# A change to a kernel

A Trainium2 kernel in Tile. Each change is traced through the code before it is run; then its result is given, and at the end why.

## The inputs

From the reference program:

~~~python
D_MODEL = 2048
BATCH = 1
SEQ = 256
DEPTH = 2
GRID_W = 64
CTX_LEN = 256
GLA_HEADS = 4
GLA_DK = 256
GLA_DV = 256
GLA_KEY_W = GLA_HEADS * GLA_DK
GLA_VAL_W = GLA_HEADS * GLA_DV
GLA_GATE_RANK = 16
GLA_TAU = 16.0
GLA_CHUNK = 64
CONV_W = D_MODEL // 2
CONV_K = 3
POOL_W = D_MODEL
POOL_WINDOWS = (2, 4, 8, 16)
POOL_GROUP = POOL_W // len(POOL_WINDOWS)
E_SIZES = (GLA_KEY_W, GLA_VAL_W, GLA_GATE_RANK, GLA_GATE_RANK, GLA_KEY_W, GLA_VAL_W,
           CONV_W, CONV_W, CONV_W, CONV_W)
E_IN = sum(E_SIZES)
E_STATE_COLS = GLA_KEY_W + GLA_VAL_W + 2 * GLA_GATE_RANK
E_MIX = GLA_VAL_W + CONV_W
O_IN = 2 * POOL_W
LN_EPS = 1e-5
kernel_name = 'hybrid_gla_shortconv_pool_deepnorm_prefix'
_drawn_inputs = setup_inputs
def setup_inputs(seed: int = 0) -> dict:
    key = jax.random.key(seed)
    ks = jax.random.split(key, 20)
    ne = (DEPTH + 1) // 2
    no = DEPTH // 2
    beta = (8.0 * DEPTH) ** -0.25
    def nrm(k, shape, s):
        return jax.random.normal(k, shape, jnp.float32) * s
    return {
        'x': nrm(ks[0], (BATCH, SEQ, D_MODEL), 1.0),
        'c': nrm(ks[1], (BATCH, D_MODEL), 1.0),
        'ctx': nrm(ks[2], (BATCH, CTX_LEN, D_MODEL), 1.0),
        'c_ctx': nrm(ks[3], (D_MODEL,), 1.0),
        'w_ada': nrm(ks[4], (DEPTH, D_MODEL, 3 * D_MODEL), 0.5 * D_MODEL ** -0.5),
        'b_ada': nrm(ks[5], (DEPTH, 3 * D_MODEL), 0.02),
        'ln_g': 1.0 + nrm(ks[6], (DEPTH, D_MODEL), 0.02),
        'ln_b': nrm(ks[7], (DEPTH, D_MODEL), 0.02),
        'w_in_e': nrm(ks[8], (ne, D_MODEL, E_IN), D_MODEL ** -0.5),
        'w_gate_f': nrm(ks[9], (ne, GLA_GATE_RANK, GLA_KEY_W), GLA_GATE_RANK ** -0.5),
        'b_gate_f': nrm(ks[10], (ne, GLA_KEY_W), 0.1),
        'w_gate_b': nrm(ks[11], (ne, GLA_GATE_RANK, GLA_KEY_W), GLA_GATE_RANK ** -0.5),
        'b_gate_b': nrm(ks[12], (ne, GLA_KEY_W), 0.1),
        'gla_norm_w': 1.0 + nrm(ks[13], (ne, GLA_DV), 0.02),
        'conv_w': nrm(ks[14], (ne, CONV_K, CONV_W), CONV_K ** -0.5),
        'w_out_e': nrm(ks[15], (ne, E_MIX, D_MODEL), beta * E_MIX ** -0.5),
        'w_in_o': nrm(ks[16], (no, D_MODEL, O_IN), D_MODEL ** -0.5),
        'w_pool': nrm(ks[17], (no, len(POOL_WINDOWS), POOL_GROUP, POOL_GROUP), POOL_GROUP ** -0.5),
        'pool_scale': 1.0 + nrm(ks[18], (no, POOL_W), 0.02),
        'w_out_o': nrm(ks[19], (no, POOL_W, D_MODEL), beta * POOL_W ** -0.5),
    }
def setup_inputs(seed=0):
    import zlib
    import numpy as np
    out = dict(_drawn_inputs(seed))
    spreads = {}
    factors = {'ctx': 6.51,
     'c_ctx': 8.0,
     'b_ada': 6.833,
     'w_gate_f': 8.0,
     'b_gate_f': 8.0,
     'w_gate_b': 8.0,
     'b_gate_b': 8.0,
     'gla_norm_w': 48.163,
     'pool_scale': 49.293}
    for name, (base, spread) in spreads.items():
        noise = np.random.default_rng([zlib.crc32(name.encode()), seed]).standard_normal(out[name].shape)
        drawn = base * np.exp(spread * noise) if base else spread * noise
        out[name] = jnp.asarray(drawn.astype(out[name].dtype))
    for name, factor in factors.items():
        out[name] = (out[name] * factor).astype(out[name].dtype)
    return out
~~~

## The kernel

This version passes the check below. Parts that the changes do not touch are left out, as marked.

~~~python
import math
from contextlib import ExitStack, contextmanager
import concourse.bass as bass
import concourse.tile as tile
from concourse import mybir
from concourse.masks import make_identity
from concourse._compat import with_exitstack
F32 = mybir.dt.float32
F32R = mybir.dt.float32r
I32 = mybir.dt.int32
AF = mybir.ActivationFunctionType
ALU = mybir.AluOpType
AX = mybir.AxisListType
PSUM = bass.MemoryType.PSUM
P = 128
D = 2048
KT = D // P
SEQ = 256
NSLOT = 31
TAU = 16.0
EPS = 1e-5
ALPHA = math.sqrt(2.0)
ADA_V = 3
ADA_SLOT = None
ADA_PE = ((), ())
HALVES = True
UF_ACT = 1
KRAW = False
GW_AT = 12
ADA_0 = {}
ADA_ORDER = "cgh"
ADA_O = 1
ADA_PRIO = 0
ADA_C = 0.8
ADA_X = 0.4
ADA_1 = 0.55
LA_LOAD = 2
FILLS = {2: [(0, 0, 2)], 4: [(0, 2, 2)], 6: [(0, 4, 2)], 8: [(0, 6, 2)]}
FILL_PRIO = 0
SPLIT_PRIO = 300
SPLIT_PRIO0 = 0
XC_PRIO = 0
SPLIT_0 = 2
ADA_ENG = ("v", "v", "v", "v")
WIDE_E = 2
WIDE_1 = (2, 3)
PRE_1 = 2
LN_PRIO = 400
WIDE_O = 2
B_V = 4500
B_X = 3000
LA_SPLIT = 1
JG = 4
STAGES = (1, 1, 2, 2, 2, 2, 2, 2, 2)
@with_exitstack
def kernel_body(
    ctx: ExitStack,
    tc: tile.TileContext,
    x: bass.AP,
    c: bass.AP,
    ctx_in: bass.AP,
    c_ctx: bass.AP,
    w_ada: bass.AP,
    b_ada: bass.AP,
    ln_g: bass.AP,
    ln_b: bass.AP,
    w_in_e: bass.AP,
    w_gate_f: bass.AP,
    b_gate_f: bass.AP,
    w_gate_b: bass.AP,
    b_gate_b: bass.AP,
    gla_norm_w: bass.AP,
    conv_w: bass.AP,
    w_out_e: bass.AP,
    w_in_o: bass.AP,
    w_pool: bass.AP,
    pool_scale: bass.AP,
    w_out_o: bass.AP,
    out: bass.AP,
):
    nc = tc.nc
    names = {}
    def nm(s):
        names[s] = names.get(s, 0) + 1
        return f"{s}_{names[s]}"
    cpool = ctx.enter_context(tc.tile_pool(name="cpool", bufs=1))
    wraw = ctx.enter_context(tc.tile_pool(name="wraw", bufs=4))
    whp = ctx.enter_context(tc.tile_pool(name="whp", bufs=4))
    wlp = ctx.enter_context(tc.tile_pool(name="wlp", bufs=4))
    s4p = ctx.enter_context(tc.tile_pool(name="s4p", bufs=NSLOT))
    accp = ctx.enter_context(tc.tile_pool(name="accp", bufs=4, space=PSUM))
    mpp = ctx.enter_context(tc.tile_pool(name="mpp", bufs=4, space=PSUM))
    @contextmanager
    def prio(offset):
        old = tc.cur_priority
        tc.cur_priority = max(0, old + offset)
        start = tc.cur_priority
        yield
        tc.cur_priority = old + tc.cur_priority - start
    def const(shape, dt, name):
        return cpool.tile(shape, dt, tag=name, name=name)
    def slot(shape, dt=F32, name="s"):
        return s4p.tile(shape, dt, tag="s4", name=nm(name))
    def mp(shape, name="mp"):
        return mpp.tile(shape, F32, tag="mp", name=nm(name))
    def acc_bank(name="acc"):
        return accp.tile([P, 512], F32, tag="acc", name=nm(name))
    def raw_tile(shape, name="raw"):
        return wraw.tile(shape, F32, tag="raw", name=nm(name))
    smp = ctx.enter_context(tc.tile_pool(name="smp", bufs=2))
    def small(shape, name):
        return smp.tile(shape, F32, tag=name, name=nm(name))
    x0, cx0, o0 = x[0], ctx_in[0], out[0]
    ident = const([P, P], F32, "ident")
    make_identity(nc, ident)
    def load_unit(src, k0, nk, n0, nw=512):
        small_ = KRAW and nk * nw <= 1024
        r = slot([P, nk, nw], F32, "kraw") if small_ else raw_tile([P, nk, nw])
        nc.sync.dma_start(
            r, src[k0 * P : (k0 + nk) * P, n0 : n0 + nw].rearrange("(k p) n -> p k n", p=P)
        )
        return r
    def split_unit(r, nk, wide=False):
        parts = []
        for j in range(0, nk, 2):
            w = min(2, nk - j)
            if wide:
                h, l = slot([P, w, 512], F32R, "swh"), slot([P, w, 512], F32R, "swl")
            else:
                h = whp.tile([P, w, 512], F32R, tag="wh", name=nm("wh"))
                l = wlp.tile([P, w, 512], F32R, tag="wl", name=nm("wl"))
            nc.scalar.copy(h, r[:, j : j + w, :])
            nc.vector.tensor_tensor(out=l, in0=r[:, j : j + w, :], in1=h.bitcast(F32), op=ALU.subtract)
            for i in range(w):
                parts.append((h[:, i, :], l[:, i, :]))
        return parts
    specs = []
    wide = set()
    n0_done = [False]
    wst = {"l": 0, "s": 0, "u": 0}
    wraws, wparts = {}, {}
    def w_ahead(nl, ns):
        top = len(specs)
        while wst["s"] < min(top, wst["u"] + ns):
            w_load(wst["s"] + 1)
            i = wst["s"]
            with prio(-SPLIT_PRIO if n0_done[0] else -SPLIT_PRIO0):
                wparts[i] = split_unit(wraws.pop(i), specs[i][2], i in wide)
            wst["s"] = i + 1
        w_load(min(top, wst["u"] + nl))
    def w_load(n):
        while wst["l"] < n:
            i = wst["l"]
            wraws[i] = load_unit(*specs[i])
            wst["l"] = i + 1
    def w_next(spec, nl=None, ns=None):
        i = wst["u"]
        assert specs[i][1:] == spec[1:], (specs[i], spec)
        w_ahead(1 + (LA_LOAD if nl is None else nl), 1 + (LA_SPLIT if ns is None else ns))
        wst["u"] = i + 1
        return wparts.pop(i)
    def mm3(acc, u, w, start, stop):
        (uh, ul), (wh, wl) = u, w
        nc.tensor.matmul(out=acc, lhsT=uh, rhs=wh, start=start, stop=False)
        nc.tensor.matmul(out=acc, lhsT=uh, rhs=wl, start=False, stop=False)
        nc.tensor.matmul(out=acc, lhsT=ul, rhs=wh, start=False, stop=stop)
    rows0 = slot([32, P], F32, "rows0")
    rows1 = slot([96, P], F32, "rows1")
    rows2 = slot([26, P], F32, "rows2")
    crow = slot([32, P], F32, "crow")
    def as_rows(ap1d):
        return ap1d.rearrange("(k p) -> k p", p=P)
    nc.sync.dma_start(crow[0:16, :], as_rows(c[0]))
    nc.scalar.dma_start(crow[16:32, :], as_rows(c_ctx))
    xcs = {}
    def load_xc(k0, n, q=nc.sync):
        w, n0 = n * P, k0 * P
        with prio(-XC_PRIO):
            xc = slot([P, 4, w], F32, "xc")
            q.dma_start(xc[:, 0:2, :], x0[:, n0 : n0 + w].rearrange("(t p) n -> p t n", p=P))
            q.dma_start(xc[:, 2:4, :], cx0[:, n0 : n0 + w].rearrange("(t p) n -> p t n", p=P))
        return xc
    nc.scalar.dma_start(rows0, as_rows(b_ada[0, 0 : 2 * D]))
    xcs[0] = load_xc(0, STAGES[0], nc.scalar)
    nc.gpsimd.dma_start(rows1[0:32, :], as_rows(b_ada[1, 0 : 2 * D]))
    nc.gpsimd.dma_start(rows1[32:48, :], as_rows(ln_g[0]))
    nc.gpsimd.dma_start(rows1[48:64, :], as_rows(ln_b[0]))
    nc.gpsimd.dma_start(rows1[64:72, :], as_rows(b_gate_f[0]))
    nc.gpsimd.dma_start(rows1[72:80, :], as_rows(b_gate_b[0]))
    nc.gpsimd.dma_start(rows1[80:88, :], as_rows(conv_w[0, 0]))
    nc.gpsimd.dma_start(rows1[88:96, :], as_rows(conv_w[0, 1]))
    nc.gpsimd.dma_start(rows2[0:8, :], as_rows(conv_w[0, 2]))
    nc.gpsimd.dma_start(rows2[8:24, :], as_rows(pool_scale[0]))
    nc.gpsimd.dma_start(rows2[24:26, :], as_rows(gla_norm_w[0]))
    sel4 = const([P, 4], F32, "sel4")
    nc.vector.tensor_reduce(out=sel4, in_=ident.rearrange("p (g v) -> p v g", g=4)[:, 0:4, :], axis=AX.X, op=ALU.add)
    sil = const([P, KT, 34], F32, "sil")
    nc.vector.memset(sil, 0.0)
    pc = mp([P, 32], "pc")
    nc.tensor.transpose(out=pc, in_=crow, identity=ident[:32, :32])
    nc.scalar.activation(sil[:, :, 2:4], pc.rearrange("p (v k) -> p k v", v=2), AF.Silu)
    colT = const([P, 154], F32, "colT")
    nbg = const([P, 16], F32, "nbg")
    bT = [colT[:, 0:32], colT[:, 32:64]]
    lngT, lnbT = colT[:, 64:80], colT[:, 80:96]
    bgT = [colT[:, 96:104], colT[:, 104:112]]
    pscT, gwT = colT[:, 136:152], colT[:, 152:154]
    cwT = [colT[:, 112:120], colT[:, 120:128], colT[:, 128:136]]
    def cols_0():
        pc0 = mp([P, 32], "pc0")
        nc.tensor.transpose(out=pc0, in_=rows0, identity=ident[:32, :32])
        nc.vector.tensor_copy(colT[:, 0:32], pc0)
    def cols_1():
        pc1 = mp([P, 122], "pc1")
        nc.tensor.transpose(out=pc1[:, 0:96], in_=rows1, identity=ident[:96, :96])
        nc.tensor.transpose(out=pc1[:, 96:122], in_=rows2, identity=ident[:26, :26])
        nc.vector.tensor_copy(colT[:, 32:154], pc1)
        nc.vector.tensor_scalar(out=nbg, in0=colT[:, 96:112], scalar1=-1.0, scalar2=None, op0=ALU.mult)
    wr_acc = slot([P, 1024], F32, "wr_acc")
    wr = wr_acc[:, 0:512].rearrange("p (k n) -> p k n", n=32)
    r_acc = wr_acc[:, 512:1024]
    nc.gpsimd.dma_start(wr, w_in_e[0][:, D : D + 32].rearrange("(k p) n -> p k n", p=P))
    def mod_rows(k0, n):
        nw = n * P
        ps = mp([P, nw], "ada")
        nk = 2048 // nw
        for half, c0 in ((0, D + k0 * P), (1, k0 * P)):
            for kk in range(0, KT, nk):
                r = load_unit(w_ada[0], kk, nk, c0, nw)
                for j in range(nk):
                    kt = kk + j
                    g = kt % 4
                    nc.tensor.matmul(
                        out=ps[32 * g : 32 * g + 32, :], lhsT=sil[:, kt, 2 - 2 * half : 34 - 2 * half], rhs=r[:, j, :],
                        start=half == 0 and kt < 4, stop=half == 1 and kt >= KT - 4,
                    )
        return ps
    arow_ins = []
    def to_cols(ps, nw):
        n = nw // P
        a = small([P, 512], "arow")
        arow_ins.append(nc.scalar.copy(a[:, :nw], ps))
        pt = mp([P, n, 4], "adaT")
        for q in range(n):
            nc.tensor.matmul(out=pt[:, q, :], lhsT=a[:, q * P : (q + 1) * P], rhs=sel4, start=True, stop=True)
        return pt
    def add_bias(dst, pt, bias, one):
        if one:
            nc.vector.scalar_tensor_tensor(out=dst, in0=pt, scalar=1.0, in1=bias, op0=ALU.add, op1=ALU.add)
        else:
            nc.vector.tensor_tensor(out=dst, in0=pt, in1=bias, op=ALU.add)
    modT = const([P, KT, 4], F32, "modT")
    scT, shT = modT[:, :, 0:2], modT[:, :, 2:4]
    uxh, uxl, uch, ucl = [], [], [], []
    for q in range(4):
        uxh.append(slot([P, 4, SEQ], F32R, "uxh"))
        uxl.append(slot([P, 4, SEQ], F32R, "uxl"))
        uch.append(slot([P, 4, SEQ], F32R, "uch"))
        ucl.append(slot([P, 4, SEQ], F32R, "ucl"))
    def utile(m, kt):
        hs, ls = (uxh, uxl) if m < 2 else (uch, ucl)
        s = slice((m % 2) * P, (m % 2) * P + P)
        return hs[kt // 4][:, kt % 4, s], ls[kt // 4][:, kt % 4, s]
    knat = [slot([P, 1024], F32, "knat") for _ in range(4)]
    W_E, W_P, W_OE, W_OO, W_O = w_in_e[0], w_pool[0], w_out_e[0], w_out_o[0], w_in_o[0]
    k0 = 0
    for n in STAGES:
        for nb in range(2):
            specs.append((W_E, k0, n, nb * 512))
        k0 += n
        for nb, kt, nk in FILLS.get(k0, ()):
            specs.append((W_E, kt, nk, 1024 + nb * 512))
            wide.add(len(specs) - 1)
    def block(src, n0, quads=range(4)):
        for q in quads:
            specs.append((src, 4 * q, 4, n0))
    OE_ORDER = [(0, (0, 2, 3)), (1, (0, 2, 3)), (0, (1,)), (1, (1,)), (2, (0, 1, 2, 3)), (3, (0, 1, 2, 3))]
    OO_ORDER = [(nb, (0, 1, 2, 3)) for nb in range(4)]
    def widen(n):
        wide.update(range(len(specs) - n, len(specs)))
    filled = [[kt + j for f in FILLS.values() for nb, kt, nk in f if nb == n for j in range(nk)] for n in range(2)]
    V_Q = [[q for q in range(4) if 4 * q not in filled[n]] for n in range(2)]
    for nb in range(2):
        block(W_E, 1024 + nb * 512, V_Q[nb])
    for nb in range(2):
        block(W_E, 2080 + nb * 512)
    for nb in range(2):
        block(W_E, 3104 + nb * 512)
    for i in range(2):
        for n0 in (5152, 6176, 7200, 4128):
            block(W_E, n0 + i * 512)
    for nb, qs in OE_ORDER:
        block(W_OE, nb * 512, qs)
    widen(WIDE_E)
    ODD = ("g0", "x0", "x1", "p0", "x2", "p1", "x3", "p2", "g1", "p3", "g2", "g3")
    for s in ODD:
        g = int(s[1])
        if s == "g0":
            wide.update(len(specs) + i for i in WIDE_1)
        if s[0] == "p":
            block(W_P[g], 0, (0,))
# ... lines 302 to 307 left out
    def stage_u(k0, n):
        w, n0 = n * P, k0 * P
        xc = xcs.pop(k0, None)
        if xc is None:
            xc = load_xc(k0, n)
        xs, cs = xc[:, 0:2, :], xc[:, 2:4, :]
        ps = mod_rows(k0, n)
        if k0 == 0:
            cols_0()
        if k0 == 4:
            cols_1()
        if k0 == GW_AT:
            gate_weights()
        pt = to_cols(ps, w)
        ks = slice(k0, k0 + n)
        add_bias(scT[:, ks, :], pt[:, :, 0:2], bT[0][:, 16 + k0 : 16 + k0 + n].unsqueeze(2).to_broadcast([P, n, 2]), True)
        add_bias(shT[:, ks, :], pt[:, :, 2:4], bT[0][:, ks].unsqueeze(2).to_broadcast([P, n, 2]), False)
        for j in range(n):
            kt = k0 + j
            if kt % 2 == 0:
                quad_u.append(slot([P, 2, 512], F32, "u"))
            u = quad_u[-1]
            px = mp([P, 512], "px")
            for t in range(2):
                nc.tensor.transpose(out=px[:, t * P : (t + 1) * P], in_=xs[:, t, j * P : (j + 1) * P], identity=ident)
                nc.tensor.transpose(out=px[:, 256 + t * P : 256 + (t + 1) * P], in_=cs[:, t, j * P : (j + 1) * P], identity=ident)
            ux, uc = u[:, kt % 2, 0:256], u[:, kt % 2, 256:512]
            nc.scalar.activation(ux, px[:, 0:256], AF.Identity, bias=shT[:, kt, 0:1], scale=scT[:, kt, 0:1])
            nc.vector.tensor_scalar(
                out=uc, in0=px[:, 256:512], scalar1=scT[:, kt, 1:2], scalar2=shT[:, kt, 1:2], op0=ALU.mult, op1=ALU.add
            )
            q, i = kt // 4, kt % 4
            nc.scalar.copy(uxh[q][:, i, :], ux)
            nc.scalar.copy(uch[q][:, i, :], uc)
            nc.vector.tensor_tensor(out=uxl[q][:, i, :], in0=ux, in1=uxh[q][:, i, :].bitcast(F32), op=ALU.subtract)
            nc.vector.tensor_tensor(out=ucl[q][:, i, :], in0=uc, in1=uch[q][:, i, :].bitcast(F32), op=ALU.subtract)
            if i == 3:
                pr = mp([P, 512], "pr")
                for g in range(4):
                    kk = kt - 3 + g
                    nc.tensor.matmul(
                        out=pr[32 * g : 32 * g + 32, :], lhsT=wr[:, kk, :], rhs=quad_u[kk // 2][:, kk % 2, :],
                        start=True, stop=True,
                    )
                if q == 0:
                    nc.vector.tensor_copy(r_acc, pr)
                else:
                    nc.vector.tensor_tensor(out=r_acc, in0=pr, in1=r_acc, op=ALU.add)
    def stage_k(k0, n):
        for nb in range(2):
            parts = w_next((W_E, k0, n, nb * 512), 0, 0)
            for m in range(4):
                acc = acc_bank("kacc")
                for j in range(n):
                    mm3(acc, utile(m, k0 + j), parts[j], j == 0, j == n - 1)
                dst = knat[m][:, nb * 512 : (nb + 1) * 512]
                if k0 == 0:
                    nc.scalar.copy(dst, acc)
                else:
                    nc.vector.tensor_tensor(out=dst, in0=acc, in1=dst, op=ALU.add)
    wps = []
    def gate_weights():
        for d, wg in enumerate((w_gate_f, w_gate_b)):
            w0 = slot([96, 1024], F32, "wg")
            nc.vector.memset(w0, 0.0)
            for b in range(3):
                nc.scalar.dma_start(w0[32 * b + 16 * d : 32 * b + 16 * d + 16, :], wg[0])
            wp = slot([96, 1024], F32R, "wp")
            nc.scalar.copy(wp, w0)
            nc.vector.tensor_tensor(out=wp[32:64, :], in0=w0[32:64, :], in1=wp[32:64, :].bitcast(F32), op=ALU.subtract)
            wps.append(wp)
    vnat = []
    def v_fill(nb, kt, nk):
        parts = w_next((W_E, kt, nk, 1024 + nb * 512), 0, 0)
        if not vnat:
            vnat.extend(slot([P, 1024], F32, "vnat") for _ in range(4))
        with prio(FILL_PRIO):
            for m in range(4):
                acc = acc_bank("vfill")
                for j in range(nk):
                    mm3(acc, utile(m, kt + j), parts[j], j == 0, j == nk - 1)
                dst = vnat[m][:, nb * 512 : (nb + 1) * 512]
                if kt == filled[nb][0]:
                    nc.scalar.copy(dst, acc)
                else:
                    nc.vector.tensor_tensor(out=dst, in0=acc, in1=dst, op=ALU.add)
    ones = const([P, P], F32, "ones")
    nc.vector.memset(ones, 1.0)
    scT1 = const([P, KT], F32, "scT1")
    shT1 = const([P, KT], F32, "shT1")
    ada_credit = [0.0, 0.0]
    def ENG(names):
        return names and [{"v": nc.vector, "g": nc.gpsimd}[n] for n in names]
    ada_bg = []
    def pump_ada(n):
        while n > 0 and ada_bg:
            try:
                next(ada_bg[0])
                n -= 1
            except StopIteration:
                ada_bg.pop(0)
    def ada_unit(layer, k0, n0):
        if not ADA_SLOT:
            r = load_unit(w_ada[layer], k0, 4, n0)
            return [r[:, j, :] for j in range(4)]
        q = {"s": nc.sync, "g": nc.gpsimd}[ADA_SLOT]
        parts = []
        for k in (k0, k0 + 2):
            r = slot([P, 2, 512], F32, "araw")
            q.dma_start(r, w_ada[layer][k * P : (k + 2) * P, n0 : n0 + 512].rearrange("(k p) n -> p k n", p=P))
            parts += [r[:, 0, :], r[:, 1, :]]
        return parts
    def ada_acc_gen(layer, n0, hold):
        ps = mp([P, 512], "adl")
        for k0 in range(0, KT, 4):
            r = ada_unit(layer, k0, n0)
            for j in range(4):
                nc.tensor.matmul(
                    out=ps[32 * j : 32 * j + 32, :], lhsT=sil[:, k0 + j, 2:34], rhs=r[j],
                    start=k0 == 0, stop=k0 == KT - 4)
            if k0 < KT - 4:
                yield
        hold.append(ps)
        yield
    gt_done = {}
    def ada_rows_gen(layer, dst, engs):
        for nb in range(4):
            if nb % 2 == 0:
                dst.append(slot([P, 2, 512], F32, "gt"))
            g = dst[nb // 2][:, nb % 2, :]
            n0 = 2 * D + nb * 512
            nc.gpsimd.dma_start(g, b_ada[layer : layer + 1, n0 : n0 + 512].to_broadcast([P, 512]))
            a = small([P, 512], "aacc1")
            for k0 in range(0, KT, 4):
                ada_accum(ada_unit(layer, k0, n0), k0, a, engs)
                if k0 == KT - 4:
                    yield
                    pb = mp([P, 512], "gtb")
                    nc.tensor.matmul(out=pb, lhsT=ones, rhs=a, start=True, stop=True)
                    nc.vector.tensor_tensor(out=g, in0=pb, in1=g, op=ALU.add)
                    gt_done.setdefault(id(dst), set()).add(nb)
                yield
    def ada_accum(r, k0, a, engs):
        e = engs[(k0 // 4) % len(engs)]
        with prio(ADA_PRIO):
            for j in range(4):
                sc = sil[:, k0 + j, 2:3]
                if k0 + j == 0:
                    e.tensor_scalar(out=a, in0=r[j], scalar1=sc, scalar2=None, op0=ALU.mult)
                else:
                    e.scalar_tensor_tensor(out=a, in0=r[j], scalar=sc, in1=a, op0=ALU.mult, op1=ALU.add)
    def ada_cols_gen(layer, n0, dst, bias, one, engs, on_pe=()):
        for nb in range(4):
            ns = slice(4 * nb, 4 * nb + 4)
            if nb in on_pe:
                hold = []
                for _ in ada_acc_gen(layer, n0 + nb * 512, hold):
                    if not hold:
                        yield
                add_bias(dst[:, ns], to_cols(hold[0], 512)[:, :, 0], bias[:, ns], one)
                yield
                continue
            a = small([P, 512], "aacc1")
            for k0 in range(0, KT, 4):
                ada_accum(ada_unit(layer, k0, n0 + nb * 512), k0, a, engs)
                yield
            yield
# ... lines 475 to 479 left out
    jobs = {
        "c": lambda: ada_cols_gen(1, D, scT1, bT[1][:, 16:32], True, ENG(ADA_ENG[0]), ADA_PE[0]),
        "h": lambda: ada_cols_gen(1, 0, shT1, bT[1][:, 0:16], False, ENG(ADA_ENG[1]), ADA_PE[1]),
        "g": lambda: ada_rows_gen(0, gt0, ENG(ADA_ENG[2])),
    }
    ada_bg.extend(jobs[n]() for n in ADA_ORDER)
    prev, k0 = None, 0
# ... lines 487 to 505 left out
    def pump(budget):
        bg_credit[0] = min(bg_credit[0], 0.0) + budget
        while bg_credit[0] > 0 and bg:
            try:
                bg_credit[0] -= next(bg[0])
            except StopIteration:
                bg.pop(0)
    def drain(gen=None):
        while bg and (gen is None or gen in bg):
            pump(1e9 if gen is None else 1)
    later = []
    def flush():
        now, later[:] = later[:], []
        for f in now:
            f()
    def tick(budget):
        flush()
        pump(budget)
        ada_credit[0] += ada_credit[1]
        pump_ada(int(ada_credit[0]))
        ada_credit[0] -= int(ada_credit[0])
    def gemm(src, n0, quads, ms, getu, accs, first=True, last=True, budget=0.0):
        for qi, q in enumerate(quads):
            parts = w_next((src, 4 * q, 4, n0))
            for j0 in range(0, 4, JG):
                for m in ms:
                    for j in range(j0, j0 + JG):
                        mm3(accs[m], getu(m, 4 * q + j), parts[j],
                            first and qi == 0 and j == 0, last and qi == len(quads) - 1 and j == 3)
            tick(budget)
    def gemm_by_tile(groups, getu, done, budget=0.0, between=None, halves=False):
        units = [(src, n0, q) for src, n0, quads, accs, last in groups for q in quads]
        parts = {}
        for i, (src, n0, q) in enumerate(units):
            parts[n0, q] = w_next((src, 4 * q, 4, n0), LA_LOAD, max(0, min(len(units) - 1 - i, LA_SPLIT)))
        for m in range(2):
            for gi, (src, n0, quads, accs, last) in enumerate(groups):
                cols = [slice(0, 256), slice(256, 512)] if halves and m else [slice(0, 512)]
                if halves and m:
                    accs.append(acc_bank("oacc"))
                for ci, cs in enumerate(cols):
                    for q in quads:
                        for j in range(4):
                            wh, wl = parts[n0, q][j]
                            mm3(accs[m + ci][:, cs], getu(m, 4 * q + j), (wh[:, cs], wl[:, cs]), q == quads[0] and j == 0, last and q == quads[-1] and j == 3)
                    if last:
                        done(m, cs, ci == len(cols) - 1)
            if m == 0 and between:
                between()
        for _ in units:
            tick(budget)
    LEVELS = (1, 2, 4, 8, 16, 32)
# ... lines 558 to 581 left out
    def to_channels(nat, dst, use_act):
        n = len(dst) * 4
        for ct in range(0, n, 2):
# ... lines 585 to 591 left out
            if use_act:
                nc.scalar.copy(d, pt)
            else:
                nc.vector.tensor_copy(d, pt)
            yield 700
    def kt_gen():
        yield from to_channels(knat[0:2], kTx, True)
        yield from to_channels(knat[2:4], kTc, True)
    gates = {}
    def gate_gen():
        pr = mp([96, 512], "rsel")
        nc.tensor.matmul(out=pr, lhsT=sel, rhs=r_acc, start=True, stop=True)
        rp = slot([96, 512], F32R, "rp")
        ins = nc.scalar.copy(rp, pr)
        nc.vector.tensor_tensor(out=rp[64:96, :], in0=pr[64:96, :], in1=rp[64:96, :].bitcast(F32), op=ALU.subtract)
        with tc.issue_after(ins.ins):
            load = nc.scalar.preload_act_table_set("natural_log_exp_and_others")
        yield 2000
        for hp in range(2):
            res = {}
            for d in range(2):
                pt = []
                g = slot([P, 4, SEQ], F32, "G")
                e = slot([P, 4, SEQ], F32, "E")
                for half in range(2):
                    a = slot([P, 2, 512], F32, "ga")
                    for i in range(2):
                        ci = half * 2 + i
                        ct = hp * 4 + ci
                        pz = mp([P, 512], "pz")
# ... lines 622 to 628 left out
                    nc.scalar.activation(a, a, AF.Ln, bias=1.0, scale=1.0)
                    h2 = slice(2 * half, 2 * half + 2)
                    nc.vector.tensor_tensor(out=a[:, :, 0:256], in0=a[:, :, 0:256], in1=g[:, h2, :], op=ALU.add)
                    nc.vector.tensor_tensor(out=a[:, :, 256:512], in0=a[:, :, 256:512], in1=e[:, h2, :], op=ALU.add)
                    pt.append(a)
                    yield 2500
                for half in range(2):
                    xin = pt[half][:, :, 0:256]
                    cin = pt[half][:, :, 256:512]
                    go = g[:, 2 * half : 2 * half + 2, :]
                    eo = e[:, 2 * half : 2 * half + 2, :]
                    for i in range(2):
                        gi, xi, ei, ci = go[:, i, :], xin[:, i, :], eo[:, i, :], cin[:, i, :]
# ... lines 642 to 667 left out
    for nb in range(2):
        accs = [acc_bank("vacc") for _ in range(4)]
        gemm(W_E, 1024 + nb * 512, V_Q[nb], range(4), utile, accs, budget=B_V)
        for m in range(4):
# ... lines 672 to 674 left out
            else:
                nc.scalar.copy(dst, accs[m])
    qT = [slot([P, 4, SEQ], F32, "qT") for _ in range(2)]
    def x_block(n0, evac, budget):
        accs = [acc_bank("xacc") for _ in range(2)]
        gemm(W_E, n0, range(4), range(2), utile, accs, budget=budget)
        for m in range(2):
            evac(m, accs[m])
# ... lines 683 to 686 left out
        later.append(lambda nb=nb, qn=qn: [0 for _ in to_channels([qn[:, 0, :], qn[:, 1, :]], [qT[nb]], True)])
# ... lines 688 to 691 left out
    def gla_gen(hp):
# ... lines 693 to 695 left out
        def halves(t, m):
            return t.rearrange("p c (n two m) -> p (c n) two m", two=2, m=m)
        def exps(t):
            nc.scalar.activation(t, t, AF.Exp, scale=-1.0 / TAU)
        def mul(o, a, b):
            nc.vector.tensor_tensor(out=o, in0=a, in1=b, op=ALU.mult)
        def sub(o, a, b):
            nc.vector.tensor_tensor(out=o, in0=a, in1=b, op=ALU.subtract)
        S = slot([P, 4, P], F32, "S")
        def scores(xk, xq, flip=0):
            ps = mp([P, 4, 32], "ps")
            for h in range(2):
                for t in range(2):
                    for ct in range(2):
                        for b in range(4):
                            k0, q0 = t * P + 32 * b, t * P + 32 * (b ^ flip)
                            nc.tensor.matmul(
                                out=ps[32 * b : 32 * b + 32, 2 * h + t, :], lhsT=xk[:, 2 * h + ct, k0 : k0 + 32],
                                rhs=xq[:, 2 * h + ct, q0 : q0 + 32], start=ct == 0, stop=ct == 1)
            return ps
        ps = scores(kt_, qt)
        nc.vector.tensor_tensor(out=S32, in0=ps, in1=two_i.unsqueeze(1).to_broadcast([P, 4, 32]), op=ALU.mult)
        yield 700
        def fill_in(m, xk, xq):
            ps = scores(xk, xq, m // 32)
            if m < 32:
                nc.vector.copy_predicated(out=S32, mask=masks[m].unsqueeze(1).to_broadcast([P, 4, 32]), data=ps)
            else:
                for b in range(4):
                    r = slice(32 * b, 32 * b + 32)
                    f = 32 * (b ^ 1)
                    nc.scalar.copy(S[r, :, f : f + 32], ps[r])
                    nc.scalar.copy(S[r, :, r], S32[r])
        todo = None
        for m in LEVELS:
# ... lines 731 to 761 left out
        def ch(t):
            return t.rearrange("p c (n t) -> p (c n) t", t=64)
# ... lines 764 to 770 left out
        yield 6500
        ps = mp([P, 4, P], "p64")
        for h in range(2):
            for t in range(2):
                lo, hi = slice(t * P, t * P + 64), slice(t * P + 64, t * P + P)
                for ct in range(2):
                    cc = 2 * h + ct
                    nc.tensor.matmul(out=ps[0:64, 2 * h + t, 64:128], lhsT=kf[:, cc, lo], rhs=gf[:, cc, hi], start=ct == 0, stop=ct == 1)
                for ct in range(2):
                    cc = 2 * h + ct
                    nc.tensor.matmul(out=ps[64:128, 2 * h + t, 0:64], lhsT=kb[:, cc, hi], rhs=gb[:, cc, lo], start=ct == 0, stop=ct == 1)
        nc.vector.tensor_copy(S[0:64, :, 64:128], ps[0:64, :, 64:128])
        nc.vector.tensor_copy(S[64:128, :, 0:64], ps[64:128, :, 0:64])
        yield 1000
        def scale(t, s, n, w=1):
            sl = t[:, :, 64 * n : 64 * (n + w)]
            mul(sl, sl, s.to_broadcast([P, 4, 64 * w]))
# ... lines 788 to 790 left out
        scale(kb, bl[:, :, 2:3], 3)
        ps = mp([P, 4, P], "pcr")
        for h in range(2):
            for d in range(2):
                k_, q_ = (kf, gf) if d == 0 else (kb, gb)
                j0, i0 = (0, P) if d == 0 else (P, 0)
                for ct in range(2):
                    cc = 2 * h + ct
                    nc.tensor.matmul(out=ps[:, 2 * h + d, :], lhsT=k_[:, cc, j0 : j0 + P], rhs=q_[:, cc, i0 : i0 + P], start=ct == 0, stop=ct == 1)
        X = slot([P, 4, P], F32, "X")
        nc.scalar.copy(X, ps)
        mul(gl2, gl[:, :, 0:1], gl[:, :, 1:2])
        mul(bl2, bl[:, :, 2:3], bl[:, :, 3:4])
# ... lines 804 to 808 left out
        C = slot([P, 4, SEQ], F32, "C")
        for h in range(2):
            ps = mp([P, 2, SEQ], "pcx")
            for t in range(2):
                n = 0
                for k_, q_ in ((kcf, gf), (kcb, gb)):
                    for ct in range(2):
                        cc = 2 * h + ct
                        nc.tensor.matmul(out=ps[:, t, :], lhsT=k_[:, cc, t * P : (t + 1) * P], rhs=q_[:, cc, :], start=n == 0, stop=n == 3)
                        n += 1
            nc.scalar.copy(C[:, 2 * h : 2 * h + 2, :], ps)
            yield 600
        ybh[hp] = slot([P, 4, SEQ], F32R, "ybh")
# ... lines 822 to 844 left out
        for t in range(2):
# ... lines 846 to 849 left out
            for q in range(2):
                wcol, hq = gwT[:, q : q + 1], ybh[hp][:, q::2, isl]
                nc.scalar.activation(hq, pt[:, q::2, :], AF.Copy, scale=wcol)
                nc.vector.scalar_tensor_tensor(
                    out=ybl[hp][:, q::2, isl], in0=pt[:, q::2, :], scalar=wcol, in1=hq.bitcast(F32), op0=ALU.mult, op1=ALU.subtract)
            yield 2000
    eps = const([P, 1], F32, "eps")
    nc.vector.memset(eps, EPS)
    last_silu = [None]
    def ln_exp_tables():
        with tc.issue_after(last_silu[0].ins):
            return nc.scalar.preload_act_table_set("natural_log_exp_and_others")
    def rsqrt_act(v):
        a, t, y = (small([P, 1], f"ra{n}") for n in "aty")
        nc.scalar.activation(t, v, AF.Ln, bias=eps, scale=1.0)
        nc.scalar.activation(y, t, AF.Exp, scale=-0.5)
        nc.vector.tensor_scalar(out=a, in0=v, scalar1=EPS, scalar2=-0.5, op0=ALU.add, op1=ALU.mult)
        nc.vector.scalar_tensor_tensor(out=t, in0=y, scalar=a, in1=y, op0=ALU.mult, op1=ALU.mult)
        nc.vector.scalar_tensor_tensor(out=y, in0=t, scalar=1.5, in1=y, op0=ALU.add, op1=ALU.mult)
        return y
# ... lines 870 to 885 left out
    def gb_evac(nb):
        gs[nb] = slot([P, 2, 512], F32, "gs")
        def f(m, a):
            nc.scalar.activation(gs[nb][:, m, :], a, AF.Silu)
        return f
    bg.append(gla_gen(0))
    bg.append(gla_gen(1))
    B = B_X
# ... lines 894 to 897 left out
    def conv(i, u, g):
# ... lines 899 to 903 left out
        for c2 in range(0, 4, 2):
# ... lines 905 to 920 left out
            nc.vector.tensor_tensor(out=dd, in0=pp, in1=dd, op=ALU.mult)
            nc.scalar.copy(yh[:, c2 : c2 + 2, :], dd)
            nc.vector.tensor_tensor(out=yl[:, c2 : c2 + 2, :], in0=dd, in1=yh[:, c2 : c2 + 2, :].bitcast(F32), op=ALU.subtract)
    for i in range(2):
        n0 = i * 512
        u = slot([P, 2, 512], F32, "ca")
        g = slot([P, 2, 512], F32, "cg")
        x_block(5152 + n0, lambda m, a: nc.scalar.copy(u[:, m, :], a), B)
        x_block(6176 + n0, lambda m, a: nc.vector.tensor_tensor(out=u[:, m, :], in0=a, in1=u[:, m, :], op=ALU.mult), B)
        def silu_evac(m, a):
            last_silu[0] = nc.scalar.activation(g[:, m, :], a, AF.Silu)
        x_block(7200 + n0, silu_evac, B)
        x_block(4128 + n0, lambda m, a: nc.vector.tensor_tensor(out=g[:, m, :], in0=a, in1=g[:, m, :], op=ALU.mult), B)
        later.append(lambda i=i, u=u, g=g: conv(i, u, g))
    def ln_blocks(src, order, getu, res, gt, budget, after, before=None, between=None, halves=False):
        rt, accs, seen = {}, {}, {}
        def add(nb, m, cs=slice(0, 512)):
            if nb not in rt:
                rt[nb] = res(nb)
            while ada_bg and not (len(gt) > nb // 2 and nb in gt_done.get(id(gt), ())):
                pump_ada(1)
            t = small([P, 512], "arow")[:, cs]
            nc.vector.tensor_tensor(out=t, in0=accs[nb][m + (cs.start > 0)][:, cs], in1=gt[nb // 2][:, nb % 2, cs], op=ALU.mult)
            r = rt[nb][:, m, cs]
            nc.vector.scalar_tensor_tensor(out=r, in0=r, scalar=ALPHA, in1=t, op0=ALU.mult, op1=ALU.add)
            parts = [r] if not (halves and m) or cs != slice(0, 512) else [r[:, 0:256], r[:, 256:512]]
            for v in parts:
                nc.vector.bn_stats(out=cst[m][:, seen_st[m], :], in_=v)
                seen_st[m] += 1
        def done(m, cs, end):
            with prio(-LN_PRIO if m else 0):
                add(order[-1][0], m, cs)
                if not end:
                    return
                mv = small([P, 2], "mv")
                nc.vector.bn_aggr(out=mv, in_=cst[m][:, 0 : seen_st[m], :])
                after(m, rt, mv[:, 0:1], mv[:, 1:2])
        seen_st = [0, 0]
        for nb, qs in order[:-1]:
            if 1 in qs:
                drain()
            if nb not in accs:
                accs[nb] = [acc_bank("oacc") for _ in range(2)]
                seen[nb] = 0
            gemm(src, nb * 512, qs, range(2), getu, accs[nb], first=seen[nb] == 0, last=seen[nb] + len(qs) == 4, budget=budget)
            seen[nb] += len(qs)
            if seen[nb] == 4:
# ... lines 968 to 972 left out
        accs[nb] = [acc_bank("oacc") for _ in range(2)]
        gemm_by_tile([(src, nb * 512, qs, accs[nb], True)], getu, done, between=between, halves=halves)
        return rt
    cst = [const([P, 4 + 4 * m, 6], F32, f"cst{m}") for m in range(2)]
    def getu_e(m, kt):
        h, l = (ybh, ybl) if kt < 8 else (yah, yal)
        i = (kt % 8) // 4
        s = slice(m * P, (m + 1) * P)
        return h[i][:, kt % 4, s], l[i][:, kt % 4, s]
    def res0(nb):
        r = slot([P, 2, 512], F32, "xr")
        nc.gpsimd.dma_start(r, x0[:, nb * 512 : (nb + 1) * 512].rearrange("(t p) n -> p t n", p=P))
        return r
# ... lines 986 to 989 left out
    def cols_ab():
        ln_exp_tables()
        pump_ada(1000)
        nc.vector.tensor_tensor(out=A1, in0=lngT, in1=scT1, op=ALU.mult)
        nc.vector.tensor_tensor(out=B1, in0=lnbT, in1=scT1, op=ALU.mult)
        nc.vector.tensor_tensor(out=B1, in0=B1, in1=shT1, op=ALU.add)
    def to_u1(m, rt, mean, var):
        rstd = rsqrt_act(var)
        ms = slice(m * P, (m + 1) * P)
        for nb in range(4):
# ... lines 1000 to 1003 left out
            r = rt[nb][:, m, :]
            nc.vector.tensor_scalar(out=r, in0=r, scalar1=mean, scalar2=rstd, op0=ALU.subtract, op1=ALU.mult)
            pt = mp([P, 4, P], "xT")
            for j in range(4):
                nc.tensor.transpose(out=pt[:, j, :], in_=r[:, j * P : (j + 1) * P], identity=ident)
            uf = ufs[nb][:, :, ms]
            for j in range(4):
# ... lines 1011 to 1013 left out
                else:
                    nc.vector.tensor_scalar(out=uf[:, j, :], in0=pt[:, j, :], scalar1=A1[:, kt : kt + 1], scalar2=B1[:, kt : kt + 1], op0=ALU.mult, op1=ALU.add)
            nc.scalar.copy(u1h[nb][:, :, ms], uf)
            nc.vector.tensor_tensor(out=u1l[nb][:, :, ms], in0=uf, in1=u1h[nb][:, :, ms].bitcast(F32), op=ALU.subtract)
    rt = ln_blocks(W_OE, OE_ORDER, getu_e, res0, gt0, B, to_u1, cols_ab, lambda: w_ahead(PRE_1 + 1, PRE_1))
    def row_steps():
        for nb in range(4):
            if nb % 2 == 0:
                dms.append([slot([P, 8, P], F32R, f"dm{i}") for i in range(3)])
            dh, dl, dx = (t[:, 4 * (nb % 2) : 4 * (nb % 2) + 4, :] for t in dms[-1])
            d = slot([P, 4, 192], F32, "d")
            uf = ufs[nb]
            nc.vector.tensor_tensor(out=d, in0=uf[:, :, 64:256], in1=uf[:, :, 0:192], op=ALU.subtract)
            for hi, lo, src in ((dh, dl, d[:, :, 0:128]), (dx[:, :, 0:64], dx[:, :, 64:128], d[:, :, 128:192])):
                nc.scalar.copy(hi, src)
                nc.vector.tensor_tensor(out=lo, in0=src, in1=hi.bitcast(F32), op=ALU.subtract)
    row_steps()
    def bcast_row(row, nb):
        t = slot([P, 512], F32, "row")
        nc.gpsimd.dma_start(t, row[nb * 512 : (nb + 1) * 512].unsqueeze(0).to_broadcast([P, 512]))
        return t
    def x1_gen():
        for nb in range(4):
            for row, op in ((ln_g[0], ALU.mult), (ln_b[0], ALU.add)):
                t = bcast_row(row, nb)
                nc.vector.tensor_tensor(out=rt[nb], in0=rt[nb], in1=t.unsqueeze(1).to_broadcast([P, 2, 512]), op=op)
                yield 1200
    ada_bg.append(ada_rows_gen(1, gt1, ENG(ADA_ENG[3])))
    ada_credit[1] = ADA_1
    B = 2500
    def getu_1(m, kt):
        s = slice(m * P, (m + 1) * P)
        return u1h[kt // 4][:, kt % 4, s], u1l[kt // 4][:, kt % 4, s]
    def o_block(n0, evac):
        accs = [acc_bank("xacc") for _ in range(2)]
        gemm(W_O, n0, range(4), range(2), getu_1, accs, budget=B)
        for m in range(2):
            evac(m, accs[m])
# ... lines 1052 to 1054 left out
    def d_block(n0, evac):
        accs = [acc_bank("xacc") for _ in range(2)]
        for q in range(4):
            parts = w_next((W_O, 4 * q, 4, n0))
            for j in range(4):
                kt = 4 * q + j
                dh, dl, dx = (t[:, kt % 8, :] for t in dms[kt // 8])
                wh, wl = parts[j]
                f, l = kt == 0, kt == KT - 1
                nc.tensor.matmul(out=accs[0], lhsT=dh, rhs=wh, start=f, stop=False)
                nc.tensor.matmul(out=accs[0], lhsT=dl, rhs=wh, start=False, stop=False)
                nc.tensor.matmul(out=accs[1], lhsT=dx, rhs=wh, start=f, stop=False)
                nc.tensor.matmul(out=accs[0], lhsT=dh, rhs=wl, start=False, stop=l)
                nc.tensor.matmul(out=accs[1], lhsT=dx, rhs=wl, start=False, stop=l)
            tick(B)
        for m in range(2):
            evac(m, accs[m])
    def pool_in(g, xp):
        X = slot([P, 4, SEQ], F32, "X1")
# ... lines 1074 to 1080 left out
        def R(t, r, n=1):
            return t[:, :, 64 * r : 64 * (r + n)]
# ... lines 1083 to 1088 left out
        else:
            tt(out=e2, in0=e2, in1=R(X, 3), op=ALU.add)
            if g == 1:
                ts(out=R(z, 0), in0=e0, scalar1=0.5, scalar2=None, op0=ALU.mult)
                tt(out=R(z, 1), in0=e1, in1=e0, op=ALU.subtract)
                stt(out=R(z, 2), in0=e1, scalar=-2.0, in1=e2, op0=ALU.mult, op1=ALU.add)
                stt(out=R(z, 3), in0=e2, scalar=-2.0, in1=e1, op0=ALU.mult, op1=ALU.subtract)
                tt(out=R(z, 2), in0=R(z, 2), in1=e0, op=ALU.subtract)
                for r, v in ((1, 1.0 / 3.0), (2, 0.25), (3, 1.0 / 3.0)):
                    ts(out=R(z, r), in0=R(z, r), scalar1=v, scalar2=None, op0=ALU.mult)
# ... lines 1099 to 1104 left out
        zl = slot([P, 4, SEQ], F32R, "zl")
        nc.scalar.copy(zh, z)
        tt(out=zl, in0=z, in1=zh.bitcast(F32), op=ALU.subtract)
        zs[g] = (zh, zl)
    def to_y1(g, gate):
# ... lines 1110 to 1112 left out
        for c2 in range(0, 4, 2):
# ... lines 1114 to 1117 left out
            for j in range(2):
                cc = c2 + j
                wcol, hq = pscT[:, 4 * g + cc : 4 * g + cc + 1], yh[:, cc, :]
                nc.scalar.activation(hq, pt[:, j, :], AF.Copy, scale=wcol)
                stt(out=yl[:, cc, :], in0=pt[:, j, :], scalar=wcol, in1=hq.bitcast(F32), op0=ALU.mult, op1=ALU.subtract)
    gates1, pooled = {}, {}
    def gate_evac(g):
        gates1[g] = slot([P, 2, 512], F32, "gate")
        def f(m, a):
            last_silu[0] = nc.scalar.activation(gates1[g][:, m, :], a, AF.Silu)
        return f
    for s in ODD:
# ... lines 1130 to 1134 left out
        elif s[0] == "x":
            xp = slot([P, 2, 512], F32, "xp")
            d_block(g * 512, lambda m, a: nc.scalar.copy(xp[:, m, :], a))
            later.append(lambda g=g, xp=xp: pool_in(g, xp))
            if g == 0:
                bg.append(x1_gen())
        elif s[0] == "p":
            accs = [acc_bank("pacc") for _ in range(2)]
            def getz(m, kt):
                c = slice(m * P, (m + 1) * P)
                return zs[g][0][:, kt, c], zs[g][1][:, kt, c]
# ... lines 1146 to 1150 left out
            else:
                pooled[g] = slot([P, 2, 512], F32, "pooled")
                for m in range(2):
                    nc.scalar.copy(pooled[g][:, m, :], accs[m])
        else:
            o_block(D + g * 512, gate_evac(g))
# ... lines 1157 to 1159 left out
    def getu_o(m, kt):
        s = slice(m * P, (m + 1) * P)
        return y1h[kt // 4][:, kt % 4, s], y1l[kt // 4][:, kt % 4, s]
# ... lines 1163 to 1171 left out
    def finish(m, rt, mean, var):
        rstd = rsqrt_act(var)
        for nb in range(4):
            r = rt[nb][:, m, :]
            nc.vector.scalar_tensor_tensor(out=r, in0=r, scalar=mean, in1=lgb[nb][:, 0, :], op0=ALU.subtract, op1=ALU.mult)
            nc.vector.scalar_tensor_tensor(out=r, in0=r, scalar=rstd, in1=lgb[nb][:, 1, :], op0=ALU.mult, op1=ALU.add)
            nc.sync.dma_start(o0[m * P : (m + 1) * P, nb * 512 : (nb + 1) * 512], r)
    ln_blocks(W_OO, OO_ORDER, getu_o, lambda nb: rt[nb], gt1, B, finish, ln_exp_tables, halves=HALVES)
_INS = ['x', 'c', 'ctx', 'c_ctx', 'w_ada', 'b_ada', 'ln_g', 'ln_b', 'w_in_e', 'w_gate_f', 'b_gate_f', 'w_gate_b',
        'b_gate_b', 'gla_norm_w', 'conv_w', 'w_out_e', 'w_in_o', 'w_pool', 'pool_scale', 'w_out_o']
_OUTS = [((1, 256, 2048), 'float32')]
def kernel(**inputs):
    import numpy as _np
    import concourse.bacc as _bacc
    import concourse.tile as _tile
    from concourse import mybir as _mybir
    from concourse.bass_utils import run_bass_kernel_spmd as _run
    nc = _bacc.Bacc("TRN2", target_bir_lowering=False, num_devices=1)
    arrays, args = {}, []
    for name in _INS:
        a = _np.ascontiguousarray(inputs[name])
        arrays[f"in_{name}_dram"] = a
        args.append(nc.dram_tensor(f"in_{name}_dram", a.shape, _mybir.dt.from_np(a.dtype), kind="ExternalInput").ap())
    for i, (shape, dtype) in enumerate(_OUTS):
        dt = _mybir.dt.from_np(_np.dtype(dtype))
        args.append(nc.dram_tensor(f"out_{i}_dram", shape, dt, kind="ExternalOutput").ap())
# ... lines 1198 to 1203 left out
~~~

## The check

Each version is built for the chip and then run in the instruction-level simulator with its race detector on. The run must end, and the outputs must be finite and agree with the reference within bounds. A version can fail by a data race, a semaphore race, a deadlock, NaN or inf, wrong values, a read of memory that it has not written, or a refusal by the build. The simulator fills memory that was never written with NaN and refuses most reads of bytes that still belong to an earlier tile. Tile gives a tile its slot at its first write; tiles of one tag take their slots in the order in which the code first writes them, while other ready work may be reordered; a deadlock over slots is found when the kernel is built.

## Change 1, to the kernel above

~~~diff
--- before.py
+++ after.py
@@ -17,6 +17,7 @@
 KT = D // P
 SEQ = 256
 NSLOT = 31
+NRAW = 12
 TAU = 16.0
 EPS = 1e-5
 ALPHA = math.sqrt(2.0)
@@ -84,9 +85,8 @@
         names[s] = names.get(s, 0) + 1
         return f"{s}_{names[s]}"
     cpool = ctx.enter_context(tc.tile_pool(name="cpool", bufs=1))
-    wraw = ctx.enter_context(tc.tile_pool(name="wraw", bufs=4))
+    wraw = ctx.enter_context(tc.tile_pool(name="wraw", bufs=NRAW))
     whp = ctx.enter_context(tc.tile_pool(name="whp", bufs=4))
-    wlp = ctx.enter_context(tc.tile_pool(name="wlp", bufs=4))
     s4p = ctx.enter_context(tc.tile_pool(name="s4p", bufs=NSLOT))
     accp = ctx.enter_context(tc.tile_pool(name="accp", bufs=4, space=PSUM))
     mpp = ctx.enter_context(tc.tile_pool(name="mpp", bufs=4, space=PSUM))
@@ -114,23 +114,25 @@
     ident = const([P, P], F32, "ident")
     make_identity(nc, ident)
     def load_unit(src, k0, nk, n0, nw=512):
-        small_ = KRAW and nk * nw <= 1024
-        r = slot([P, nk, nw], F32, "kraw") if small_ else raw_tile([P, nk, nw])
-        nc.sync.dma_start(
-            r, src[k0 * P : (k0 + nk) * P, n0 : n0 + nw].rearrange("(k p) n -> p k n", p=P)
-        )
-        return r
-    def split_unit(r, nk, wide=False):
+        w = 1024 // nw
+        pieces = []
+        for k in range(k0, k0 + nk, w):
+            n = min(w, k0 + nk - k)
+            r = wraw.tile([P, n, nw], F32R, tag="raw", name=nm("raw"))
+            w_src = src[k * P : (k + n) * P, n0 : n0 + nw].rearrange("(k p) n -> p k n", p=P)
+            nc.sync.dma_start(r, w_src.bitcast(F32R))
+            pieces.append((r.bitcast(F32), n))
+        return pieces
+    def split_unit(pieces, nk, wide=False):
         parts = []
-        for j in range(0, nk, 2):
-            w = min(2, nk - j)
+        for r, w in pieces:
             if wide:
                 h, l = slot([P, w, 512], F32R, "swh"), slot([P, w, 512], F32R, "swl")
             else:
                 h = whp.tile([P, w, 512], F32R, tag="wh", name=nm("wh"))
-                l = wlp.tile([P, w, 512], F32R, tag="wl", name=nm("wl"))
-            nc.scalar.copy(h, r[:, j : j + w, :])
-            nc.vector.tensor_tensor(out=l, in0=r[:, j : j + w, :], in1=h.bitcast(F32), op=ALU.subtract)
+                l = r.bitcast(F32R)
+            nc.scalar.copy(h, r)
+            nc.vector.tensor_tensor(out=l, in0=r, in1=h.bitcast(F32), op=ALU.subtract)
             for i in range(w):
                 parts.append((h[:, i, :], l[:, i, :]))
         return parts
@@ -226,12 +228,12 @@
         nk = 2048 // nw
         for half, c0 in ((0, D + k0 * P), (1, k0 * P)):
             for kk in range(0, KT, nk):
-                r = load_unit(w_ada[0], kk, nk, c0, nw)
+                r = [p[:, i, :] for p, w in load_unit(w_ada[0], kk, nk, c0, nw) for i in range(w)]
                 for j in range(nk):
                     kt = kk + j
                     g = kt % 4
                     nc.tensor.matmul(
-                        out=ps[32 * g : 32 * g + 32, :], lhsT=sil[:, kt, 2 - 2 * half : 34 - 2 * half], rhs=r[:, j, :],
+                        out=ps[32 * g : 32 * g + 32, :], lhsT=sil[:, kt, 2 - 2 * half : 34 - 2 * half], rhs=r[j],
                         start=half == 0 and kt < 4, stop=half == 1 and kt >= KT - 4,
                     )
         return ps
@@ -408,8 +410,7 @@
                 ada_bg.pop(0)
     def ada_unit(layer, k0, n0):
         if not ADA_SLOT:
-            r = load_unit(w_ada[layer], k0, 4, n0)
-            return [r[:, j, :] for j in range(4)]
+            return [p[:, i, :] for p, w in load_unit(w_ada[layer], k0, 4, n0) for i in range(w)]
         q = {"s": nc.sync, "g": nc.gpsimd}[ADA_SLOT]
         parts = []
         for k in (k0, k0 + 2):
~~~

### Trace

1. The diff, hunk by hunk.
 - Hunk 1: adds `NRAW = 12`.
 - Hunk 2: pool `wraw` goes from 4 to `NRAW` buffers; pool `wlp` is deleted.
 - Hunk 3: `load_unit` now writes several tiles of tag "raw", dtype F32R, through `nc.sync.dma_start(r, w_src.bitcast(F32R))`, and returns pairs of an F32 view and a count. `split_unit` takes those pairs; in the narrow case `l` is the raw tile itself, seen as F32R, instead of a "wl" tile.
 - Hunk 4: `mod_rows` flattens the pieces into the list `r` and uses `r[j]` as the moving operand.
 - Hunk 5: `ada_unit` flattens the pieces in the same way.
 No PSUM tile and no explicit semaphore is touched.

2. Space. Before: `wraw` held tiles `[P, 4, 512]` F32, 4 * 512 * 4 = 8192 bytes, times 4 buffers = 32768; `wlp` held `[P, 2, 512]`, 4096 bytes, times 4 = 16384. Together 49152 bytes per partition. After: one piece is at most 1024 elements, 4096 bytes, times 12 = 49152. The total does not grow, so space cannot refuse the build here.

3. Shapes and indices of the pieces. `w = 1024 // nw`.
 - nw = 512, nk = 4, k0 = 4: w = 2, pieces at k = 4 and 6, each n = 2, shape [128, 2, 512].
 - nw = 512, nk = 1 (the first stage, `STAGES[0] = 1`): one piece, n = min(2, 1) = 1, shape [128, 1, 512].
 - nw = 128 in `mod_rows(0, 1)`: nk = 2048 // 128 = 16, w = 8, pieces at k = 0 and 8, n = 8, shape [128, 8, 128].
 - nw = 256 in the later stages: nk = 8, w = 4; the kk = 0 trip gives pieces at 0 and 4, the kk = 8 trip gives 8 and 12.
 The flattened list has 16, 8 or 4 entries in ascending k, so `r[j]` is row block kk + j, as `r[:, j, :]` was. The values reach the same matmuls. `split_unit` visits pieces of width 2 or 1, which match the old `min(2, nk - j)` steps. No index is out of bounds.

4. Is the in-place remainder safe? The lines are `nc.scalar.copy(h, r)` and then `tensor_tensor(out=l, in0=r, in1=h.bitcast(F32), op=ALU.subtract)` with `l` on the bytes of `r`. ScalarE reads r before VectorE overwrites it, because the subtraction needs `h`, which that copy produces. Within the subtraction, input and output are identical in address, step and size, so each element is read before its own result is written; the half-split 2-port trouble concerns shifted overlaps and single-source operations, and `tensor_tensor` has no 2-port mode. Both SBUF inputs start at partition 0. The `bitcast` views refer to the same tile, whose accesses Tile tracks. The later matmuls read `l` after the write. This closes for values and for races.

5. Could 12 raw slots deadlock now that a raw tile lives until its matmuls? In `gemm`, `w_next` calls `w_ahead(3, 2)`: units up to u+3 loaded and up to u+2 split. That is 3 units of 2 pieces, 6 slots, with 6 left for background `ada_unit` loads of 2 pieces each.
 In `gemm_by_tile` over the last W_OE block, four units are split before any matmul. `widen(WIDE_E)` puts the last two into "s4" slots, so their raw pieces come free after the subtraction. Units 0 and 1 hold 2 * 2 = 4 raw slots. The `between` call `w_ahead(PRE_1 + 1, PRE_1)` splits two more units and loads a third: 6 more slots. The sum is 10 of 12, below the limit. The "wh" tag keeps its 4 buffers and its order.
 Loads that belong to `ada_accum` or `mod_rows` end at reads that do not wait for a later raw tile. Parts of `ln_blocks` and `ada_cols_gen` are left out, so only the printed holds are counted; on those, no cycle shows.

6. Is the new DMA legal for its queue? Before, the line was `nc.sync.dma_start(r, src[...])` with `r` an F32 tile and an F32 weight in DRAM: same dtype, no cast. Now the destination is `wraw.tile([P, n, nw], F32R, ...)` and the source is `w_src.bitcast(F32R)`. The question is whether matching the labels makes it a plain copy.
 The Trainium skill, page "DMA: Bandwidth & Descriptors", lists casting during a DMA as a feature of the software path only, issued from GpSimd. It adds that a float32r source is read as float32, so that a float32r destination always counts as a cast, and that these splits are enforced at build time. The source's `bitcast(F32R)` therefore does not help: it is taken as float32, while the destination remains float32r, so the two sides differ. `nc.sync` is the SP queue, which uses the hardware path. The operand is not legal there.

7. Is there a printed path on which this DMA is avoided or issued elsewhere? `load_unit` has no branch left: the `small_` choice is gone, and every piece goes through the one `nc.sync.dma_start`. The first call is in `mod_rows(0, 1)` of the first stage, through `load_unit(w_ada[0], 0, 16, 2048, 128)`, since the constant `STAGES` leaves no alternative. The `r.bitcast(F32)` view is made only after the DMA has been issued, so the instruction carries the F32R tile as its destination.
 As a comparison among the printed loads, the other DMA destinations are F32, among them `rows0`, `rows1`, `rows2`, `crow`, `xc`, `wr`, `w0`, `araw`, `g`, `t`, and the F32R tile `wp` is filled by `nc.scalar.copy(wp, w0)` from an F32 load. So the older code has no printed DMA into an F32R tile that would show the form to be accepted.

8. Remaining places. `wlp` has no printed user left after hunk 3. `raw_tile` stays defined but has no printed caller. `rhs=r[j]` in `mod_rows` is an F32 view, as `sil` is F32, so the two matmul operands still agree in dtype. `ada_accum` reads F32 views in `tensor_scalar` and `scalar_tensor_tensor`. None of these adds a fault.

9. Weighing. Values, order, space and slot counts close on the printed lines. The one fault is met while the kernel is being built, on every schedule: a hardware-queue DMA with a float32r destination, which counts as a dtype cast and is reserved for GpSimd. It comes at the first weight load, before any simulation could show anything else. The remaining doubt is whether the builder treats two equal float32r labels as a plain copy, against the statement in step 6. The forecast is a refusal by the build.

Verdict before the run: the build refuses it (chance of passing: 13 in 100).

### Result

The version was refused by the build.

~~~text
ValueError: only gpsimd can initiate dmas that cast (dtypes that differ, or float32r to float32r), but attempted to cast in_=AP(tensor=DRamTensorHandle(name='in_w_ada_dram', shape=VecI64([2, 2048, 6144]), dtype=dt.float32r, base_partition=0, manual_sbuf_range=None, manual_base_name=None, donated_from=None), offset=2048, ap=[[6144, 128], [786432, 8], [1, 128]], const_val=None, runtime_checks=(), dep_tracking_offset=None) to out=AP(tensor=Tile(name='raw_1_138', shape=VecI64([128, 8, 128]), dtype=dt.float32r, base_partition=0, manual_sbuf_range=None, manual_base_name=None, donated_from=None), offset=0, ap=[[1024, 128], [128, 8], [1, 128]], const_val=None, runtime_checks=(), dep_tracking_offset=None)
  line 491, in kernel_body: stage_u(k0, n)
  line 316, in stage_u: ps = mod_rows(k0, n)
  line 231, in mod_rows: r = [p[:, i, :] for p, w in load_unit(w_ada[0], kk, nk, c0, nw) for i in range(w)]
  line 123, in load_unit: nc.sync.dma_start(r, w_src.bitcast(F32R))
~~~

## Trying a fix

Step 6 found it: the float32r source `in_w_ada_dram` and the float32r tile `raw_1_138`, [128, 8, 128], count as a cast, which `nc.sync` cannot issue. A repair must give both DMA sides float32, keeping the bytes exact and the in-place F32R remainder.

~~~diff
--- before.py
+++ after.py
@@ -121,6 +121,7 @@
             r = wraw.tile([P, n, nw], F32R, tag="raw", name=nm("raw"))
             w_src = src[k * P : (k + n) * P, n0 : n0 + nw].rearrange("(k p) n -> p k n", p=P)
-            nc.sync.dma_start(r, w_src.bitcast(F32R))
-            pieces.append((r.bitcast(F32), n))
+            v = r.bitcast(F32)
+            nc.sync.dma_start(v, w_src)
+            pieces.append((v, n))
         return pieces
     def split_unit(pieces, nk, wide=False):
~~~

Source and destination are both float32, so the load is a plain copy on the sync queue. The subtraction still writes `l` as F32R before its matmuls. Space stays at 49152 bytes, and the counted hold is 10 of 12 raw slots. The main new risk is a build rule that asks every writer of an F32R matmul operand to write float32r, which the DMA no longer does; a hold in left-out lines is a smaller one. Passing is somewhat more likely. Chance of passing: 66 in 100.

The patched version was refused by the build.

~~~text
DOES NOT COMPILE: [INTERNAL_ERROR] [NCC_INLA001] Unhandled exception with message: === BIR verification failed ===
Reason: Instruction output is consumed by FP32r matmult I-272 but is not rounded to FP32r
Instruction: I-200
Opcode: DMACopy
Instruction Source: (DMACopy: I-200)Source Kernel "kernel:"File "kernel.py",line 124
Output index: 0
Argument AP:
Access Pattern: [[512,128],[1,512]]
Offset: 0
Memory Location: {raw_5_199}@SB<0,56352>(128x2048)#Internal DebugInfo: <raw_5_199||[128, 1, 512]>
[cut]
~~~

### A second try, on top of the first

The cast refusal is gone, so its cause was right. A fault now shows: matmult I-272, consuming in FP32r, is tied to the output of DMACopy I-200 into `raw_5_199`, [128, 1, 512]. Line 124 is `nc.sync.dma_start(v, w_src)`. The float32 load writes this tile, then `split_unit` subtracts in place through `l = r.bitcast(F32R)` and `mm3` reads `l`. The verifier faults the load although the subtraction follows. The float32 load into the tile of change 1's in-place line sets this off. A float32r DMA would be a cast, and rounding there would lose the remainder. The repair must give `l` a tile written only as F32R. Taking it from tag "raw" keeps the short pieces, the 12 shared slots and the removal of `wlp`. Wide remainders already have their own tiles.

~~~diff
--- before.py
+++ after.py
@@ -132,5 +132,5 @@
             else:
                 h = whp.tile([P, w, 512], F32R, tag="wh", name=nm("wh"))
-                l = r.bitcast(F32R)
+                l = wraw.tile([P, w, 512], F32R, tag="raw", name=nm("wl"))
             nc.scalar.copy(h, r)
             nc.vector.tensor_tensor(out=l, in0=r, in1=h.bitcast(F32), op=ALU.subtract)
~~~

The subtraction is now the only writer of each narrow `l`, with F32R output; the loaded tile is read only as float32. Space stays at 49152 bytes. The risk is a slot cycle. Around the last W_OE block, four remainders and four new remainders, plus the two loaded pieces of the next unit, hold 10 of 12 slots; the sources are freed before the next load. Background loads end at their own reads. Left-out orders keep some doubt, but passing is likely. Chance of passing: 83 in 100.

The patched version passed the check.

The run confirms that the plain float32 load and a separate F32R remainder pass together; it was not run on a chip. The patch cures both refusals. It gives up the in-place remainder, so each narrow piece takes a second "raw" slot; the short pieces, the 12 shared slots and the removal of `wlp` stay. The 10-of-12 count is not proven as a peak. The printed code shows no other place to mend.

## Why change 1 failed

Equal float32r labels do not make a plain copy: by the builder's rule and the Trainium skill's page "DMA: Bandwidth & Descriptors", a float32r destination always casts, and a cast belongs to GpSimd. Before the change, F32 tiles loaded from F32 weights protected these lines.

The second rule is the verifier's: a load that it ties to an FP32r matmul must itself write float32r, and a later F32R subtraction over the same tile does not excuse it. The separate "wl" tiles kept to this rule before.

On a chip. The build refuses this version, so no program exists and nothing reaches a chip.

The trace in hindsight. Step 6 decided it, and step 7 closed the escape by showing that `load_unit` has no other branch.

The first result settles the doubt left in step 9: two equal float32r labels are not taken as a plain copy. Step 4 looked at the order and values of the in-place remainder, but not at whether the verifier accepts a tile that a load writes and an FP32r matmul reads. The verifier's refusal came once the load was plain float32.

The runs refute neither the order nor the values in step 4, since no version with the in-place remainder reached the simulator. The slot use of step 5 was unchanged in the first patch, and that build reached the verifier without a slot deadlock being reported. The version that passed uses the slots differently, and its pass shows only that its own use does not deadlock.

To carry over. When a change makes a DMA write its destination as float32r, check which engine issues it: it counts as a cast even from a float32r source, and only gpsimd may initiate a casting DMA. If the load is made plain float32 instead, check that no FP32r matmul reads the loaded tile, even after an in-place F32R write.
